# A change to a kernel

A Trainium2 kernel in Tile. Each change is traced through the code before it is run; then its result is given, and at the end why.

## The inputs

From the reference program:

~~~python
D_MODEL = 4096
BATCH = 1
SEQ = 256
DEPTH = 1
GRID_W = 64
CTX_LEN = 256
HEAD_DIM = 128
D_ATT = D_MODEL // 2
N_Q_HEADS = D_ATT // HEAD_DIM
N_KV_HEADS = N_Q_HEADS // 4
Q_PER_KV = N_Q_HEADS // N_KV_HEADS
D_KV = N_KV_HEADS * HEAD_DIM
D_LRU = D_MODEL // 2
LRU_BLOCKS = 16
LRU_BLOCK_DIM = D_LRU // LRU_BLOCKS
CONV_WIDTH = 4
CONV_PAD = (2, 1)
LRU_C = 8.0
ROPE_THETA = 10000.0
Q_BLOCK = 128
D_MIX = D_ATT + D_LRU
D_IN = D_ATT + 2 * D_KV + D_ATT + D_LRU + D_LRU
SPLITS = (D_ATT, D_ATT + D_KV, D_ATT + 2 * D_KV, 2 * D_ATT + 2 * D_KV, 2 * D_ATT + 2 * D_KV + D_LRU)
EPS = 1e-6
kernel_name = "hymba_rglru_gqa_dit_layer"
_drawn_inputs = setup_inputs
def setup_inputs(seed: int = 0) -> dict:
    key = jax.random.key(seed)
    ks = jax.random.split(key, 20)
    f32 = jnp.float32
    nrm = lambda k, shape, s: jax.random.normal(k, shape, f32) * s
    a0 = jax.random.uniform(ks[16], (DEPTH, 2, D_LRU), f32, 0.9, 0.999)
    a_base = a0 ** (1.0 / LRU_C)
    lam = jnp.log(a_base) - jnp.log1p(-a_base)
    return {
        "x": nrm(ks[0], (BATCH, SEQ, D_MODEL), 1.0),
        "c": nrm(ks[1], (BATCH, D_MODEL), 1.0),
        "ctx": nrm(ks[2], (BATCH, CTX_LEN, D_MODEL), 1.0),
        "c_ctx": nrm(ks[3], (D_MODEL,), 1.0),
        "w_ada": nrm(ks[4], (DEPTH, D_MODEL, 3 * D_MODEL), D_MODEL ** -0.5),
        "b_ada": nrm(ks[5], (DEPTH, 3 * D_MODEL), 0.01),
        "norm_w": 1.0 + nrm(ks[6], (DEPTH, D_MODEL), 0.01),
        "w_in": nrm(ks[7], (DEPTH, D_MODEL, D_IN), D_MODEL ** -0.5),
        "q_norm_w": 1.0 + nrm(ks[8], (DEPTH, HEAD_DIM), 0.01),
        "k_norm_w": 1.0 + nrm(ks[9], (DEPTH, HEAD_DIM), 0.01),
        "conv_w": nrm(ks[10], (DEPTH, CONV_WIDTH, D_LRU), CONV_WIDTH ** -0.5),
        "conv_b": nrm(ks[11], (DEPTH, D_LRU), 0.01),
        "lru_wa": nrm(ks[12], (DEPTH, 2, LRU_BLOCKS, LRU_BLOCK_DIM, LRU_BLOCK_DIM), LRU_BLOCK_DIM ** -0.5),
        "lru_ba": nrm(ks[13], (DEPTH, 2, D_LRU), 0.01),
        "lru_wx": nrm(ks[14], (DEPTH, 2, LRU_BLOCKS, LRU_BLOCK_DIM, LRU_BLOCK_DIM), LRU_BLOCK_DIM ** -0.5),
        "lru_bx": nrm(ks[15], (DEPTH, 2, D_LRU), 0.01),
        "lru_lambda": lam,
        "out_norm_att": 1.0 + nrm(ks[17], (DEPTH, D_ATT), 0.01),
        "out_norm_lru": 1.0 + nrm(ks[18], (DEPTH, D_LRU), 0.01),
        "w_out": nrm(ks[19], (DEPTH, D_MIX, D_MODEL), D_MIX ** -0.5),
    }
def setup_inputs(seed=0):
    import zlib
    import numpy as np
    out = dict(_drawn_inputs(seed))
    spreads = {}
    factors = {'b_ada': 4.221,
     'norm_w': 8.0,
     'q_norm_w': 8.0,
     'k_norm_w': 8.0,
     'conv_b': 8.0,
     'lru_ba': 64.0,
     'lru_bx': 64.0,
     'out_norm_att': 63.911,
     'out_norm_lru': 63.83}
    for name, (base, spread) in spreads.items():
        noise = np.random.default_rng([zlib.crc32(name.encode()), seed]).standard_normal(out[name].shape)
        drawn = base * np.exp(spread * noise) if base else spread * noise
        out[name] = __import__('jax').numpy.asarray(drawn.astype(out[name].dtype))
    for name, factor in factors.items():
        out[name] = (out[name] * factor).astype(out[name].dtype)
    return out
~~~

## The kernel

This version passes the check below. Parts that the changes do not touch are left out, as marked.

~~~python
import math
from contextlib import ExitStack
import concourse.bass as bass
import concourse.tile as tile
from concourse import mybir
from concourse._compat import with_exitstack
F32 = mybir.dt.float32
F32R = mybir.dt.float32r
AF = mybir.ActivationFunctionType
ALU = mybir.AluOpType
AX = mybir.AxisListType
D = 4096
SEQ = 256
CTX = 256
NT = SEQ + CTX
KT = D // 128
G = 4
NG = KT // G
HD = 128
NKV = 4
QPK = 4
NH = 16
D_ATT = 2048
D_KV = 512
D_LRU = 2048
NB = 16
EPS = 1e-6
C_Q, C_K, C_V, C_GA, C_XL, C_GL = 0, 2048, 2560, 3072, 5120, 7168
RAW = 6
MOD_V = 0
GATE_EVENTS = (28, 4, 4, 4, 4, 2, 2, 2, 2, 4, 4, 2, 0, 11, 11, 11, 11, 11, 11, 11, 5)
NCONST = 128 + 2 + 4 * 128
@with_exitstack
def kernel_body(
    ctx: ExitStack,
    tc: tile.TileContext,
    x: bass.AP,
    c: bass.AP,
    cx: bass.AP,
    c_ctx: bass.AP,
    w_ada: bass.AP,
    b_ada: bass.AP,
    norm_w: bass.AP,
# ... lines 44 to 54 left out
    out_norm_lru: bass.AP,
    w_out: bass.AP,
    consts: bass.AP,
    out: bass.AP,
):
    nc = tc.nc
    V, S, T = nc.vector, nc.scalar, nc.tensor
    cp = ctx.enter_context(tc.tile_pool(name="cp", bufs=1))
    h4 = ctx.enter_context(tc.tile_pool(name="h4", bufs=22))
    a8 = ctx.enter_context(tc.tile_pool(name="a8", bufs=6))
    rawp = ctx.enter_context(tc.tile_pool(name="rawp", bufs=RAW))
    hlp = ctx.enter_context(tc.tile_pool(name="hlp", bufs=6))
    lrp = ctx.enter_context(tc.tile_pool(name="lrp", bufs=4))
    t2p = ctx.enter_context(tc.tile_pool(name="t2p", bufs=4))
    gap = ctx.enter_context(tc.tile_pool(name="gap", bufs=1))
    smp = ctx.enter_context(tc.tile_pool(name="smp", bufs=2))
    drp = ctx.enter_context(tc.tile_pool(name="drp", bufs=1, space=bass.MemoryType.DRAM))
    psp = ctx.enter_context(tc.tile_pool(name="psp", bufs=8, space=bass.MemoryType.PSUM))
    ctx.enter_context(tc.manual_schedule())
    def h4t(shape, dt=F32):
        return h4.tile(shape, dt, tag="h4", name="h4t")
    def a8t(shape, dt=F32):
        return a8.tile(shape, dt, tag="a8", name="a8t")
    def t2t(shape, dt=F32):
        return t2p.tile(shape, dt, tag="t2", name="t2t")
    def lrt(shape, dt=F32):
        return lrp.tile(shape, dt, tag="lr", name="lrt")
    def bank():
        return psp.tile([128, 512], F32, tag="ps", name="ps")
    events = []
    def ev(fn, *loads):
        return (fn, loads)
    def play():
        loads = [l for _, ls in events for l in ls]
        tiles, nxt = [], 0
        for fn, ls in events:
            while nxt < len(loads) and len(tiles) < RAW:
                shape, src = loads[nxt]
                raw = rawp.tile(shape, F32, tag="raw", name="raw")
                nc.sync.dma_start(raw, src)
                tiles.append(raw)
                nxt += 1
            mine, tiles = tiles[: len(ls)], tiles[len(ls) :]
            fn(*mine)
    def skew(items, stages):
        out_ = []
        for t in range(len(items) + len(stages) - 1):
            def step(t=t):
                for s in reversed(range(len(stages))):
                    if 0 <= t - s < len(items):
                        stages[s](items[t - s])
            out_.append(ev(step))
        return out_
    def spread(steps, sides):
        total = sum(len(p) for _, p in steps)
        done = [0] * len(sides)
        at = 0
        for pre, pieces in steps:
            events.extend(pre)
            for p in pieces:
                events.append(p)
                at += 1
                for i, (lst, a, b) in enumerate(sides):
                    want = int(len(lst) * min(max((at / total - a) / (b - a), 0.0), 1.0) + 1e-6)
                    events.extend(lst[done[i] : want])
                    done[i] = max(want, done[i])
        for i, (lst, a, b) in enumerate(sides):
            events.extend(lst[done[i] :])
    con = cp.tile([128, 130], F32, name="con")
    ident = con[:, 0:128]
    sel = con[:, 128:130]
    epsc = cp.tile([128, 1], F32, name="epsc")
    ones_c = cp.tile([128, 1], F32, name="ones_c")
    par_t = lrt([128, 512])
    par = par_t[:, 0:384].rearrange("p (i n) -> p i n", i=3)
    cin = par_t[:, 384 : 384 + 2 * KT].rearrange("p (v k) -> p v k", v=2)
    nc.sync.dma_start(cin[:, 0, :], c[0].rearrange("(p k) -> p k", p=128))
    nc.sync.dma_start(cin[:, 1, :], c_ctx.rearrange("(p k) -> p k", p=128))
    sc32 = [lrt([128, KT // 2, 32]) for _ in range(2)]
    sc = cp.tile([128, 2, KT], F32, name="sc")
    tnh = smp.tile([128, 2, KT], F32, tag="cs", bufs=1, name="tnh")
    for i in range(2):
        V.memset(sc32[i], 0.0)
    V.memset(epsc, EPS)
    V.memset(ones_c, 1.0)
    V.memset(par, 0.0)
    S.activation(tnh, cin, AF.Tanh, scale=0.5)
    V.scalar_tensor_tensor(out=tnh, in0=tnh, scalar=1.0, in1=cin, op0=ALU.add, op1=ALU.mult)
    V.tensor_scalar_mul(sc, tnh, 0.5)
    for i in range(2):
        for v in range(2):
            V.tensor_copy(sc32[i][:, :, v], sc[:, v, KT // 2 * i : KT // 2 * i + KT // 2])
    root = cp.tile([128, 1], F32, name="root")
    S.activation(root, epsc, AF.Sqrt)
    parT = cp.tile([128, 3, 128], F32, name="parT")
# ... lines 150 to 155 left out
    lp = cp.tile([128, 2, 32], F32, name="lp")
    rope = cp.tile([128, 2, 2, 128], F32, name="rope")
    gT = cp.tile([128, KT], F32, name="gT")
    st = cp.tile([128, 4, NG], F32, name="st")
    rs = cp.tile([128, 4], F32, name="rs")
    xg, cg = [], []
    def load_stream(dst, src):
        for g in range(NG):
            a = h4t([128, 2, 512])
            nc.sync.dma_start(a, src[0, :, 512 * g : 512 * g + 512].rearrange("(t p) d -> p t d", p=128))
            dst.append(a)
    def load_first_params():
        nc.sync.dma_start(con, consts[:, 0:130])
        nc.sync.dma_start(par[0:96, 0, :], b_ada[0].rearrange("(j p) -> j p", p=128))
        nc.sync.dma_start(par[96:128, 0, :], norm_w[0].rearrange("(j p) -> j p", p=128))
    def load_params():
        nc.sync.dma_start(par[0:16, 1, :], out_norm_att[0].rearrange("(j p) -> j p", p=128))
        nc.sync.dma_start(par[16:32, 1, :], out_norm_lru[0].rearrange("(j p) -> j p", p=128))
        nc.sync.dma_start(par[32:48, 1, :], conv_b[0].rearrange("(j p) -> j p", p=128))
        nc.sync.dma_start(par[48:112, 1, :], conv_w[0].rearrange("k (j p) -> (k j) p", p=128))
        nc.sync.dma_start(par[112:113, 1, :], k_norm_w)
        nc.sync.dma_start(par[0:32, 2, :], lru_ba[0].rearrange("d (j p) -> (d j) p", p=128))
        nc.sync.dma_start(par[32:64, 2, :], lru_bx[0].rearrange("d (j p) -> (d j) p", p=128))
        nc.sync.dma_start(par[64:96, 2, :], lru_lambda[0].rearrange("d (j p) -> (d j) p", p=128))
    def row_stat(s, tiles, g):
        for t in range(2):
            j = t2t([128, 512])
            S.activation(j, tiles[g][:, t], AF.Square, accum_out=st[:, 2 * s + t, g : g + 1])
    def row_rstd(s):
        r = rs[:, 2 * s : 2 * s + 2]
        V.reduce_sum(out=r, in_=st[:, 2 * s : 2 * s + 2], axis=AX.X)
        S.activation(r, r, AF.Sqrt, bias=epsc, scale=1.0 / D)
        V.reciprocal(out=r, in_=r)
    def params(*rows):
        pp = bank()
        for i in rows:
            T.transpose(pp[:, 128 * i : 128 * i + 128], par[:, i, :], ident)
        V.tensor_copy(parT[:, rows[0] : rows[-1] + 1], pp[:, 128 * rows[0] : 128 * rows[-1] + 128].rearrange("p (i n) -> p i n", n=128))
        if rows[0] == 0:
            V.tensor_scalar_add(b_sc, b_sc, 1.0)
        else:
            V.tensor_scalar_mul(parT[:, 2, 0:64], parT[:, 2, 0:64], 0.5)
            V.tensor_scalar_mul(parT[:, 1, 0:32], parT[:, 1, 0:32], 0.5)
    def decay():
        tl = smp.tile([128, 4, 32], F32, tag="cs", bufs=1, name="tl")
# ... lines 201 to 206 left out
        V.tensor_tensor(out=tl[:, 2], in0=tl[:, 1], in1=tl[:, 1], op=ALU.mult)
        V.memset(tl[:, 3], 1.0 / 17.0)
        for k in (15, 13, 11, 9, 7, 5, 3, 1):
            V.tensor_tensor(out=tl[:, 3], in0=tl[:, 3], in1=tl[:, 2], op=ALU.mult)
            V.tensor_scalar_add(tl[:, 3], tl[:, 3], 1.0 / k)
        V.tensor_tensor(out=tl[:, 3], in0=tl[:, 3], in1=tl[:, 1], op=ALU.mult)
        V.tensor_scalar(out=tl[:, 0], in0=tl[:, 0], scalar1=0.0, scalar2=4.0, op0=ALU.max, op1=ALU.mult)
        V.scalar_tensor_tensor(out=lp[:, 0], in0=tl[:, 3], scalar=8.0, in1=tl[:, 0], op0=ALU.mult, op1=ALU.add)
        V.tensor_scalar_mul(lp[:, 1], lp[:, 0], -1.0)
    def rope_events(w):
        tabs = []
        def load():
            tab = lrt([128, 2, 2, 128])
            nc.sync.dma_start(tab.rearrange("p t f d -> p (t f d)"), consts[:, 130:642])
            tabs.append(tab)
            for t in range(2):
                nc.sync.dma_start(rope[:, t, 0], w.to_broadcast([128, 128]))
                rv = rope[:, t, 1].rearrange("p (a h f) -> p a h f", a=2, h=2)
                wv = w.rearrange("o (a h f) -> o a h f", a=2, h=2)
                for a in range(2):
                    for h in range(2):
                        nc.sync.dma_start(rv[:, a, h], wv[:, a, 1 - h].to_broadcast([128, 32]))
        def mul():
            V.tensor_tensor(out=rope, in0=rope, in1=tabs[0], op=ALU.mult)
        return [ev(load), ev(mul)]
    def mod_events(k0, nk, out_):
        n = 128 * nk
        step = 1024 // n
        quads = KT // 4
        evs = []
        for part, col0 in enumerate((128 * k0, D + 128 * k0)):
            on_v = MOD_V if part == 1 and nk == G else 0
            v_quads = [(quads * (2 * i + 1)) // (2 * on_v) for i in range(on_v)]
            p_quads = [q for q in range(quads) if q not in v_quads]
            src = w_ada[0, :, col0 : col0 + n].rearrange("(p k) n -> p k n", p=128)
            d = {}
            def on_vector(w, k, first, d=d, step=step, n=n):
                if first:
                    d["acc"] = [lrt([128, n]) for _ in range(2)]
                for v in range(2):
                    a = d["acc"][v]
                    for i in range(step):
                        s_ = sc[:, v, k + i : k + i + 1]
                        if first and i == 0:
                            V.tensor_scalar_mul(a, w[:, i], s_)
                        else:
                            V.scalar_tensor_tensor(out=a, in0=w[:, i], scalar=s_, in1=a, op0=ALU.mult, op1=ALU.add)
            def on_tensor(*ws, k, d=d, step=step, n=n, p_quads=p_quads):
                if k == 4 * p_quads[0]:
                    d["ps"] = bank()[:, 0:n]
                for i in range(step * len(ws)):
                    quad, q = divmod(k + i, 4)
                    T.matmul(
                        d["ps"][32 * q : 32 * q + 32, :],
                        sc32[(k + i) // (KT // 2)][:, (k + i) % (KT // 2)],
                        ws[i // step][:, i % step],
                        start=quad == p_quads[0],
# ... lines 264 to 266 left out
            k = 0
            while k < KT:
                quad = k // 4
                if quad in v_quads:
                    for kk in range(k, k + 4, step):
                        evs.append(ev(lambda w, kk=kk, f=on_vector, first=kk == 4 * v_quads[0]: f(w, kk, first),
                                      ([128, step, n], src[:, kk : kk + step])))
                    k += 4
                else:
                    m = max(4, step)
                    evs.append(ev(lambda *ws, k=k, f=on_tensor: f(*ws, k=k),
                                  *(([128, step, n], src[:, kk : kk + step]) for kk in range(k, k + m, step))))
                    k += m
            def row(d=d, n=n):
                r = t2t([128, n])
                S.copy(r, d["ps"])
                out_.append((r, d.get("acc")))
            if part == 0:
                evs.append(row)
            else:
                evs.append(row)
        return [e if isinstance(e, tuple) else ev(e) for e in evs]
    hx, hc = [None] * NG, [None] * NG
    abs_ = {}
    def coeff_events(k0, nk, rows):
        d = {}
        def sums():
            po = d["po"] = bank()
            for i, (row, acc) in enumerate(rows):
                for j in range(nk):
                    o, b = 8 * i + 2 * j, slice(128 * j, 128 * j + 128)
                    T.matmul(po[:, o : o + 2], row[:, b], sel, start=True, stop=acc is None, skip_group_check=True)
                    if acc is not None:
                        for v in range(2):
                            T.matmul(po[:, o + v : o + v + 1], acc[v][:, b], ones_c, start=False, stop=v == 1, skip_group_check=True)
        def fin():
            pv = d["po"][:, 0:16].rearrange("p (i j v) -> p i j v", i=2, v=2)[:, :, 0:nk]
            ab = smp.tile([128, 2, G, 2], F32, tag="ab", name="ab")[:, :, 0:nk]
            js = slice(k0, k0 + nk)
            V.tensor_tensor(out=ab[:, 0], in0=pv[:, 0], in1=b_sh[:, js].unsqueeze(2).to_broadcast([128, nk, 2]), op=ALU.add)
            V.tensor_tensor(out=ab[:, 1], in0=pv[:, 1], in1=b_sc[:, js].unsqueeze(2).to_broadcast([128, nk, 2]), op=ALU.add)
            V.tensor_tensor(out=ab[:, 1], in0=ab[:, 1], in1=nw[:, js].unsqueeze(2).to_broadcast([128, nk, 2]), op=ALU.mult)
            abs_[k0] = ab
        return [ev(sums), ev(fin)]
    def scale_rows(k0, nk, ss=(0, 1)):
        g, b = k0 // G, slice(128 * (k0 % G), 128 * (k0 % G + nk))
        for s in ss:
            xs = (xg, cg)[s][g]
            for t in range(2):
                S.activation(xs[:, t, b], xs[:, t, b], AF.Copy, scale=rs[:, 2 * s + t : 2 * s + t + 1])
    def prep_events(k0, nk, ss=(0, 1)):
        d = {}
        def turn(i):
            g, k = divmod(k0 + i, G)
            for s in ss:
                hh_ = (hx, hc)[s]
                if hh_[g] is None:
                    hh_[g] = [h4t([128, G, 256], F32R) for _ in range(2)]
            pt = d["pt", i] = bank()
            for s in ss:
                for t in range(2):
                    j = 2 * s + t
                    T.transpose(pt[:, 128 * j : 128 * j + 128], (xg, cg)[s][g][:, t, 128 * k : 128 * k + 128], ident)
        def modulate(i):
            g, k = divmod(k0 + i, G)
            ht = d["ht", i] = t2t([128, 2, 256])
            pt = d["pt", i]
            for s in ss:
                f = dict(scale=abs_[k0][:, 1, i, s : s + 1], bias=abs_[k0][:, 0, i, s : s + 1])
                S.activation(ht[:, s], pt[:, 256 * s : 256 * s + 256], AF.Identity, **f)
                S.activation((hx, hc)[s][g][0][:, k], pt[:, 256 * s : 256 * s + 256], AF.Identity, **f)
        def rest(i):
            g, k = divmod(k0 + i, G)
            for s in ss:
                hh = (hx, hc)[s][g]
                V.tensor_tensor(out=hh[1][:, k], in0=d["ht", i][:, s], in1=hh[0][:, k].bitcast(F32), op=ALU.subtract)
        return [ev(lambda: scale_rows(k0, nk, ss))] + skew(list(range(nk)), [turn, modulate, rest])
    units = []
    def unit(w_l, k0, kw, c0, cw):
        units.append(dict(load=([128, kw, cw], w_l[128 * k0 : 128 * (k0 + kw), c0 : c0 + cw].rearrange("(k p) n -> p k n", p=128))))
        return len(units) - 1
    def conv(u):
        if u >= len(units):
            return []
        shape, _ = units[u]["load"]
        def split(raw):
            hi = hlp.tile(shape, F32R, tag="hl", name="whi")
            lo = hlp.tile(shape, F32R, tag="hl", name="wlo")
            S.copy(hi, raw)
            V.tensor_tensor(out=lo, in0=raw, in1=hi.bitcast(F32), op=ALU.subtract)
            units[u]["hl"] = (hi, lo)
        return [ev(split, units[u]["load"])]
    def W(u, k, c, n):
        return tuple(p[:, k, c : c + n] for p in units[u]["hl"])
    accs = {}
    def acc_tile(name):
        if name not in accs:
            accs[name] = a8t([128, 4, 512])
        return accs[name]
    def accum(a, ps, k0):
        if k0 == 0:
            V.tensor_copy(a, ps)
        else:
            V.tensor_tensor(out=a, in0=ps, in1=a, op=ALU.add)
    pending = []
    def flush():
        for f in pending:
            f()
        pending.clear()
    def piece(mms, done=None):
        def go():
            mms()
            flush()
            if done is not None:
                pending.append(done)
        return ev(go)
    def kv_pieces(u, k0, nk, cw, c0, s, parts):
        hh_ = (hx, hc)[s]
        out_ = []
# ... lines 386 to 401 left out
            def done(d=d, name=name, cb=cb):
                accum(acc_tile(name)[:, 2 * s : 2 * s + 2, cb : cb + 256], d["ps"].rearrange("p (t n) -> p t n", t=2), k0)
# ... lines 404 to 406 left out
                def both(mms=mms):
                    mms(0)
                    mms(1)
# ... lines 410 to 412 left out
        out_ = []
        for pr in pairs:
            d = {}
            def mms(i0, i1, d=d, pr=pr):
                if i0 == 0:
                    d["ps"] = bank()
                for i in range(i0, i1):
                    g, k = divmod(k0 + i, G)
                    for z in range(3):
                        for j, (cc, b, s) in enumerate(pr):
                            hi, lo = (p[:, k] for p in (hx, hc)[s][g])
                            wh, wl = W(u, i, cc, 128)
                            a, b_ = ((wh, hi), (wh, lo), (wl, hi))[z]
                            f, e = i == 0 and z == 0 and j == 0, i == nk - 1 and z == 2 and j == 1
                            T.matmul(d["ps"][:, 256 * j : 256 * j + 256], a, b_, start=f, stop=e, skip_group_check=True)
            def done(d=d, pr=pr):
                b, s = pr[0][1:]
                a = acc_tile(f"l{b // 4}")
                if pr[0][2] != pr[1][2]:
                    accum(a[:, b % 4], d["ps"], k0)
                else:
                    accum(a[:, b % 4 : b % 4 + 2, 256 * s : 256 * s + 256], d["ps"].rearrange("p (b t) -> p b t", b=2), k0)
# ... lines 435 to 441 left out
    for k0, nk in groups:
# ... lines 443 to 446 left out
        )
    def group_steps(gi, ss):
        k0, nk = groups[gi]
        cw = 1024 // nk
# ... lines 451 to 465 left out
    def with_conv(steps, ahead=2):
        return [(conv(u + ahead), pieces) for u, pieces in steps]
# ... lines 468 to 471 left out
    def first_loads():
        load_first_params()
        load_stream(xg, x)
    events.append(ev(load_first_params))
    events.extend(first[:2])
    events.append(ev(lambda: load_stream(xg, x)))
    events.extend(first[2:5])
    events.append(ev(lambda: (load_stream(cg, cx), load_params())))
    events.extend(first[5:])
    events.append(ev(lambda: params(0)))
    events.extend(rows_ev)
    events.extend(coeff_events(*groups[0], rows0))
    for g in range(NG):
        events.append(ev(lambda g=g: row_stat(0, xg, g)))
    events.append(ev(lambda: row_rstd(0)))
    events.extend(prep_events(*groups[0], (0,)))
    for u in range(3):
        events.extend(conv(u))
    spread([([], p) for _, p in group_steps(0, (0,))], [([ev(lambda g=g: row_stat(1, cg, g)) for g in range(NG)], 0.0, 1.0)])
    events.append(ev(flush))
    events.append(ev(lambda: row_rstd(1)))
    events.extend(prep_events(*groups[0], (1,)))
    gate_q = []
    for gi, gr in enumerate(groups):
        sides = []
        if gi + 1 < len(groups):
            nxt = groups[gi + 1]
            rows = []
# ... lines 500 to 502 left out
        if gi == 1:
            sides.append(([ev(lambda: (params(1, 2), decay()))] + rope_events(k_norm_w), 0.2, 1.0))
        if gi == len(groups) - 1:
            sides.append((gate_q, 0.0, 1.0))
        if gi == 0:
            st0 = group_steps(0, (1,))
            spread([([], st0[0][1]), (conv(3), st0[1][1]), (conv(4), st0[2][1])], sides)
        elif gi == len(groups) - 1:
            last_group = (group_steps(gi, (0, 1)), sides)
        else:
            spread(with_conv(group_steps(gi, (0, 1))), sides)
    def gate_events(j):
        d = {}
        src = w_ada[0, :, 2 * D + 512 * j : 2 * D + 512 * j + 512].rearrange("(p k) n -> p k n", p=128)
        def mul(w, k):
            if k == 0:
                d["acc"] = gap.tile([128, 512], F32, tag="ga", name="gacc")
            for i in range(2):
                s_ = sc[:, 0, k + i : k + i + 1]
                if k + i == 0:
                    V.tensor_scalar_mul(d["acc"], w[:, i], s_)
                else:
                    V.scalar_tensor_tensor(out=d["acc"], in0=w[:, i], scalar=s_, in1=d["acc"], op0=ALU.mult, op1=ALU.add)
        def sums():
            d["pg"] = bank()
            for i in range(4):
                T.matmul(d["pg"][:, i : i + 1], d["acc"][:, 128 * i : 128 * i + 128], ones_c, start=True, stop=True)
        def fin():
            V.tensor_tensor(out=gT[:, 4 * j : 4 * j + 4], in0=d["pg"][:, 0:4], in1=b_ga[:, 4 * j : 4 * j + 4], op=ALU.add)
        return [ev(lambda w, k=k: mul(w, k), ([128, 2, 512], src[:, k : k + 2])) for k in range(0, KT, 2)] + [ev(sums), ev(fin)]
    gate_all = [e for j in range(8) for e in gate_events(j)]
    gate_at = [0]
    def gate_some(i):
        a = gate_at[0]
        gate_at[0] = a + GATE_EVENTS[i]
        return gate_all[a : gate_at[0]]
    gate_q.extend(gate_some(0))
    q_units = [[[unit(w_in[0], G * g + 2 * h, 2, C_Q + 512 * j, 512) for h in range(2)] for g in range(NG)] for j in range(4)]
    def gate_units(c0):
        return [[[unit(w_in[0], G * g, G, c0 + 512 * j + 256 * h, 256) for h in range(2)] for g in range(NG)] for j in range(4)]
    ga_units, gl_units = gate_units(C_GA), gate_units(C_GL)
    o_units = [[[unit(w_out[0], G * g + 2 * h, 2, 512 * j, 512) for h in range(2)] for g in range(NG)] for j in range(8)]
    spread(with_conv(last_group[0]), last_group[1])
    xl_d = drp.tile([4, 128, 4, 512], F32, name="xl_d")
    def spill():
        for i in range(4):
            nc.sync.dma_start(xl_d[i], accs[f"l{i}"])
            accs[f"l{i}"] = None
    def rows_steps(us, left, done):
        ps = []
        steps = []
        for g in range(NG):
            for h in range(2):
                u = us[g][h]
                def mms(t, u=u, g=g, h=h):
                    if g == 0 and h == 0:
                        ps.append(bank())
                    tk = slice(128 * t, 128 * t + 128)
                    for i in range(2):
                        hi, lo = (p[:, 2 * h + i, tk] for p in left[g])
                        wh, wl = W(u, i, 0, 512)
                        f, e = g == 0 and h == 0 and i == 0, g == NG - 1 and h == 1 and i == 1
                        T.matmul(ps[t], hi, wh, start=f, stop=False)
                        T.matmul(ps[t], hi, wl, start=False, stop=False)
                        T.matmul(ps[t], lo, wh, start=False, stop=e)
                end = g == NG - 1 and h == 1
                steps.append([u, [
                    piece(lambda mms=mms: mms(0), (lambda: done(0, ps)) if end else None),
                    piece(lambda mms=mms: mms(1), (lambda: done(1, ps)) if end else None),
                ]])
        return steps
    def cols_steps(us, done):
        ps = []
        steps = []
        for g in range(NG):
            for h in range(2):
                u = us[g][h]
                def mms(m, u=u, g=g, h=h):
                    if g == 0 and m == 0:
                        ps.append(bank())
                    o = ps[h][:, 256 * m : 256 * m + 256]
                    for k in range(G):
                        hi, lo = (p[:, k] for p in hx[g])
                        wh, wl = W(u, k, 128 * m, 128)
                        f, e = g == 0 and k == 0 and m == 0, g == NG - 1 and k == G - 1 and m == 1
                        T.matmul(o, wh, hi, start=f, stop=False, skip_group_check=True)
                        T.matmul(o, wh, lo, start=False, stop=False, skip_group_check=True)
                        T.matmul(o, wl, hi, start=False, stop=e, skip_group_check=True)
                end = g == NG - 1
                steps.append([u, [
                    piece(lambda mms=mms: mms(0)),
                    piece(lambda mms=mms: mms(1), (lambda h=h: done(h, ps[h])) if end else None),
                ]])
        return steps
    def norm_cols(ss):
        S.activation(ss, ss, AF.Sqrt, bias=epsc, scale=1.0 / HD)
        V.reciprocal(out=ss, in_=ss)
    def sum_squares(src, ss):
        for n in range(4):
            j = t2t([128, 128])
            S.activation(j, src[:, n], AF.Square, accum_out=ss[:, n : n + 1])
    def scale_heads(src, ss, dst):
        V.tensor_tensor(out=dst, in0=src, in1=ss.unsqueeze(2).to_broadcast([128, 4, 128]), op=ALU.mult)
    def rotate(a, t):
        o = t2t([128, 4, 128])
        av = a.rearrange("p n (a h f) -> p n a h f", a=2, h=2)
        ov = o.rearrange("p n (a h f) -> p n a h f", a=2, h=2)
        sv = rope[:, t, 1].rearrange("p (a h f) -> p a h f", a=2, h=2)
        for ax in range(2):
            for h in range(2):
                V.tensor_tensor(
                    out=ov[:, :, ax, h], in0=av[:, :, ax, 1 - h],
                    in1=sv[:, ax, h].unsqueeze(1).to_broadcast([128, 4, 32]), op=ALU.mult,
                )
        V.tensor_tensor(out=a, in0=a, in1=rope[:, t, 0].unsqueeze(1).to_broadcast([128, 4, 128]), op=ALU.mult)
        V.tensor_tensor(out=a, in0=a, in1=o, op=ALU.add)
    res = {}
    def key_events():
        d = {}
        def kv(t):
            return accs["k"][:, t].rearrange("p (n d) -> p n d", n=4)
        def start():
            d["ss"] = smp.tile([128, 4, 4], F32, tag="ss", name="ss")
            for t in range(4):
                sum_squares(kv(t), d["ss"][:, t])
        def norm():
            norm_cols(d["ss"])
        def mul(t):
            scale_heads(kv(t), d["ss"][:, t], kv(t))
            if t < 2:
                rotate(kv(t), t)
        def turn(t):
            d["pt", t] = bank()
            for n in range(4):
                T.transpose(d["pt", t][:, 128 * n : 128 * n + 128], kv(t)[:, n], ident)
        def put(t):
            if t == 0:
                res["kT"] = a8t([128, 4, 512])
            dst = res["kT"][:, :, 128 * t : 128 * t + 128]
            src = d["pt", t].rearrange("p (n k) -> p n k", n=4)
            if t < 2:
                S.copy(dst, src)
            else:
                S.activation(dst, src, AF.Copy, scale=kwc)
        return [ev(start), ev(norm)] + skew([0, 1, 2, 3], [mul, turn, put])
    att = [None, None]
    scale = HD ** -0.5
    def q_head_events(j, ps):
        d = {}
        def pv(t):
            return ps[t].rearrange("p (n d) -> p n d", n=4)
        def start():
            d["ss"] = smp.tile([128, 4, 4], F32, tag="ss", name="ss")
            for t in range(2):
                sum_squares(pv(t), d["ss"][:, t])
        def norm():
            norm_cols(d["ss"][:, 0:2])
        def mul():
            d["aa"] = [t2t([128, 4, 128]) for _ in range(2)]
            for t in range(2):
                scale_heads(pv(t), d["ss"][:, t], d["aa"][t])
        def turn(t):
            d["pt", t] = bank()
            for n in range(4):
                T.transpose(d["pt", t][:, 128 * n : 128 * n + 128], d["aa"][t][:, n], ident)
        def put(t):
            if t == 0:
                res["qT"] = h4t([128, 4, 256])
            S.copy(res["qT"][:, :, 128 * t : 128 * t + 128], d["pt", t].rearrange("p (n k) -> p n k", n=4))
        return [ev(start), ev(norm), ev(mul)] + skew([0, 1], [lambda t: rotate(d["aa"][t], t), turn, put])
    def attend_events(kv):
        d = {}
        def scores(it):
            b, h = it
            if it == (0, 0) and kv % 2 == 0:
                att[kv // 2] = a8t([128, 8, 256])
            d["sc", it] = bank()
            T.matmul(d["sc", it], res["qT"][:, h, 128 * b : 128 * b + 128], res["kT"][:, kv], start=True, stop=True)
        def softmax(it):
            mx = d["mx", it] = smp.tile([128, 2], F32, tag="mx", bufs=3, name="mx")
            V.reduce_max(out=mx[:, 0:1], in_=d["sc", it], axis=AX.X)
            V.tensor_scalar_mul(mx[:, 0:1], mx[:, 0:1], -scale)
            p = d["p", it] = t2t([128, 512])
            S.activation(p, d["sc", it], AF.Exp, bias=mx[:, 0:1], scale=scale, accum_out=mx[:, 1:2])
        def weigh(it):
            mx = d["mx", it]
            V.reciprocal(out=mx[:, 1:2], in_=mx[:, 1:2])
            V.tensor_scalar_mul(d["p", it], d["p", it], mx[:, 1:2])
        def turn(it):
            pt = d["pt", it] = bank()
            for k in range(4):
                T.transpose(pt[:, 128 * k : 128 * k + 128], d["p", it][:, 128 * k : 128 * k + 128], ident)
        def put(it):
            b, h = it
            if h % 2 == 0:
                d["pT", b, h // 2] = h4t([128, 4, 2, 128])
            S.copy(d["pT", b, h // 2][:, :, h % 2], d["pt", it].rearrange("p (k q) -> p k q", k=4))
        def values(it):
            b, h = it
            if h % 2 == 0:
                return
            i = h // 2
            if i == 0:
                d["po", b] = bank()
            for k in range(4):
                T.matmul(
                    d["po", b][:, 256 * i : 256 * i + 256], accs["v"][:, k, 128 * kv : 128 * kv + 128],
                    d["pT", b, i][:, k].rearrange("p h q -> p (h q)"), start=i == 0 and k == 0, stop=i == 1 and k == 3,
                    skip_group_check=True,
                )
        def keep(it):
            b, h = it
            if h != 3:
                return
            po = d["po", b].rearrange("p (h q) -> p h q", h=4)
            S.copy(att[kv // 2][:, 4 * (kv % 2) : 4 * (kv % 2) + 4, 128 * b : 128 * b + 128], po)
            sm = post[:, 1024 + 512 * b : 1024 + 512 * b + 512]
            if kv == 0:
                S.activation(sm, d["po", b], AF.Square)
            else:
                d["sq", b] = t2t([128, 512])
                S.activation(d["sq", b], d["po", b], AF.Square)
        def gather(it):
            b, h = it
            if h == 3 and kv > 0:
                sm = post[:, 1024 + 512 * b : 1024 + 512 * b + 512]
                V.tensor_tensor(out=sm, in0=sm, in1=d["sq", b], op=ALU.add)
        return skew([(b, h) for b in range(2) for h in range(4)], [scores, softmax, weigh, turn, put, values, keep, gather])
    def rstd_att_events():
        d = {}
        def sums():
            d["ps"] = bank()
            for b in range(2):
                for h in range(4):
                    T.matmul(
                        d["ps"][:, 128 * b : 128 * b + 128], ones, post[:, 1024 + 512 * b + 128 * h : 1024 + 512 * b + 128 * h + 128],
                        start=b == 0 and h == 0, stop=b == 1 and h == 3, skip_group_check=True,
                    )
        return [ev(sums), ev(lambda: rstd(d["ps"][:, 0:256], D_ATT, r_att))]
    def rstd(ps, n, r):
        S.activation(r, ps, AF.Sqrt, bias=epsc, scale=1.0 / n)
        V.reciprocal(out=r, in_=r)
    lru = [None, None]
    lw = {}
    def lru_load(n):
        if n >= NB:
            return
        wg = lrt([128, 2, 2, 128])
        for z, wz in enumerate((lru_wa, lru_wx)):
            nc.sync.dma_start(wg[:, :, z], wz[0, :, n].rearrange("d i j -> i d j"))
        xin = lrt([128, 2, 256])
        nc.sync.dma_start(xin, xl_d[n // 4, :, n % 4].rearrange("p (s t) -> p s t", s=2))
        lw[n] = wg, xin
    def lru_events(n):
        d = {}
        nn = slice(n, n + 1)
        def conv1():
            if n % 8 == 0:
                lru[n // 8] = a8t([128, 8, 256])
            wg, xin = lw[n]
            u = d["u"] = lrt([128, 2, 256])
            S.activation(u, xin, AF.Identity, scale=cvw[2][:, nn], bias=cvb[:, nn])
            for k, (a, b) in ((1, (slice(1, 256), slice(0, 255))), (0, (slice(2, 256), slice(0, 254))), (3, (slice(0, 255), slice(1, 256)))):
                V.scalar_tensor_tensor(out=u[:, :, a], in0=xin[:, :, b], scalar=cvw[k][:, nn], in1=u[:, :, a], op0=ALU.mult, op1=ALU.add)
        def uf():
            return d["u"].rearrange("p s t -> p (s t)")
        def gate(r, z):
            d["g", z] = bank()
            T.matmul(d["g", z], lw[n][0][:, r, z], uf(), start=True, stop=True)
        def q(r):
            return slice(16 * r + n, 16 * r + n + 1)
        def tha(r):
            S.activation(d["TH"][:, r], d["g", 0], AF.Tanh, scale=0.5, bias=hba[:, q(r)])
        def thx(r):
            S.activation(d["TI"][:, r], d["g", 1], AF.Tanh, scale=0.5, bias=hbx[:, q(r)])
            S.activation(d["A"][:, r], d["TH"][:, r], AF.Exp, scale=lp[:, 1, q(r)], bias=lp[:, 1, q(r)])
            S.activation(d["TH"][:, r], d["TH"][:, r], AF.Tanh, scale=lp[:, 0, q(r)], bias=lp[:, 0, q(r)])
        def square(r):
            d["sq"] = t2t([128, 512])
            S.activation(d["sq"], d["A"][:, r], AF.Square)
        def gain(r):
            V.scalar_tensor_tensor(out=d["TH"][:, r], in0=d["sq"], scalar=1.0, in1=d["TH"][:, r], op0=ALU.add, op1=ALU.mult)
        def s2():
            gate(0, 0)
        def s3():
            d["A"], d["TH"], d["TI"] = (h4t([128, 2, 512]) for _ in range(3))
            tha(0)
            gate(0, 1)
        def s4():
            thx(0)
            gate(1, 0)
        def s5():
            lru_load(n + 1)
            square(0)
            tha(1)
            gate(1, 1)
        def s6():
            gain(0)
            thx(1)
            square(1)
        def s7():
            gain(1)
            V.scalar_tensor_tensor(
                out=d["TI"], in0=d["TI"], scalar=1.0, in1=uf().unsqueeze(1).to_broadcast([128, 2, 512]), op0=ALU.add, op1=ALU.mult
            )
        def s8():
            S.activation(d["TH"], d["TH"], AF.Sqrt, scale=0.25)
        def s9():
            V.tensor_tensor(out=d["TI"], in0=d["TI"], in1=d["TH"], op=ALU.mult)
        def s10():
            A, B, H = d["A"], d["TI"], d["TH"]
            for r in range(2):
                cs, xs = ((slice(256, 512), slice(0, 256)), (slice(511, 255, -1), slice(255, None, -1)))[r]
                last = slice(511, 512) if r == 0 else slice(256, 257)
                V.tensor_tensor_scan(out=H[:, r, cs], data0=A[:, r, cs], data1=B[:, r, cs], initial=0.0, op0=ALU.mult, op1=ALU.add)
                V.tensor_tensor_scan(out=H[:, r, xs], data0=A[:, r, xs], data1=B[:, r, xs], initial=H[:, r, last], op0=ALU.mult, op1=ALU.add)
        def s11():
            o = lru[n // 8][:, n % 8]
            V.tensor_tensor(out=o, in0=d["TH"][:, 0, 0:256], in1=d["TH"][:, 1, 0:256], op=ALU.add)
            if n == 0:
                S.activation(sm_l, o, AF.Square)
            else:
                d["sq"] = t2t([128, 256])
                S.activation(d["sq"], o, AF.Square)
        def s12():
            if n:
                V.tensor_tensor(out=sm_l, in0=sm_l, in1=d["sq"], op=ALU.add)
        return [ev(f) for f in (conv1, s2, s3, s4, s5, s6, s7, s8, s9, s10, s11, s12)]
    def rstd_lru_events():
        d = {}
        def sums():
            d["ps"] = bank()
            T.matmul(d["ps"][:, 0:256], ones, sm_l, start=True, stop=True)
        return [ev(sums), ev(lambda: rstd(d["ps"][:, 0:256], D_LRU, r_lru))]
    def gate_done(j, dst, onw):
        def done(h, ps):
            for m in range(2):
                o = ps[:, 256 * m : 256 * m + 256]
                sg = t2t([128, 256])
                n = 4 * j + 2 * h + m
                S.activation(sg, o, AF.Tanh, scale=0.5)
                V.scalar_tensor_tensor(out=sg, in0=sg, scalar=1.0, in1=o, op0=ALU.add, op1=ALU.mult)
                a = dst[n // 8][:, n % 8]
                V.scalar_tensor_tensor(out=a, in0=a, scalar=onw[:, n : n + 1], in1=sg, op0=ALU.mult, op1=ALU.mult)
        return done
    mh = [None] * 8
    def mixed_events(r):
        def src():
            return (att + lru)[r // 2][:, 4 * (r % 2) : 4 * (r % 2) + 4]
        def mul():
            rb = (r_att if r < 4 else r_lru).unsqueeze(1).to_broadcast([128, 4, 256])
            V.tensor_tensor(out=src(), in0=src(), in1=rb, op=ALU.mult)
        def high():
            mh[r] = h4t([128, 4, 256], F32R), h4t([128, 4, 256], F32R)
            S.copy(mh[r][0], src())
        def low():
            V.tensor_tensor(out=mh[r][1], in0=src(), in1=mh[r][0].bitcast(F32), op=ALU.subtract)
        return [ev(mul), ev(high), ev(low)]
    post_t = []
    class Post:
        def __getitem__(self, i):
            return post_t[0][i]
    post = Post()
    def make_post():
        post_t.append(a8t([128, 2048]))
        V.memset(ones, 1.0)
    class Late:
        pass
    def start_post():
        nonlocal ones, r_att, r_lru, sm_l
        t = a8t([128, 2048])
        post_t.append(t)
        ones, r_att, r_lru, sm_l = t[:, 0:128], t[:, 128:384], t[:, 384:640], t[:, 640:896]
        V.memset(ones, 1.0)
    ones = r_att = r_lru = sm_l = None
    lru_all = [e for n in range(NB) for e in lru_events(n)]
    n_lru = len(lru_all)
    cuts = [n_lru * i // 9 for i in range(10)]
    def lru_some(i):
        return lru_all[cuts[i] : cuts[i + 1]]
    q_ps = []
    att_side = []
    for j in range(4):
        hold = []
        sides = [(gate_some(1 + j), 0.0, 1.0)]
        if j == 0:
            sides.append(([ev(spill)] + key_events() + [ev(start_post)] + rope_events(q_norm_w) + [ev(lambda: lru_load(0))], 0.05, 0.9))
        else:
            sides.append((att_side, 0.0, 1.0))
            sides.append((lru_some(j - 1), 0.0, 1.0))
        def q_done(t, ps, hold=hold):
            if t == 0:
                hold.extend(ps)
        spread(with_conv(rows_steps(q_units[j], hx, q_done)), sides)
        class Ps:
            def __init__(self, h):
                self.h = h
            def __getitem__(self, t):
                return self.h[t]
# ... lines 902 to 920 left out
    def out_events(j, d):
        def load():
            d["xr"] = a8t([128, 2, 512])
            nc.sync.dma_start(d["xr"], x[0, :, 512 * j : 512 * j + 512].rearrange("(t p) d -> p t d", p=128))
        def turn():
            d["pg"] = bank()
            for i in range(4):
                n = 4 * j + i
                T.matmul(d["pg"][:, 128 * i : 128 * i + 128], gT[:, n : n + 1].to_broadcast([128, 128]), ident, start=True, stop=True)
        def put():
            d["gb"] = t2t([128, 512])
            S.copy(d["gb"], d["pg"])
        return [ev(load), ev(turn), ev(put)]
    for j in range(8):
        d = {}
        def o_done(t, ps, j=j, d=d):
            o = t2t([128, 512])
            V.tensor_tensor(out=o, in0=ps[t], in1=d["gb"], op=ALU.mult)
            V.tensor_tensor(out=d["xr"][:, t], in0=d["xr"][:, t], in1=o, op=ALU.add)
            stores.append(lambda: nc.sync.dma_start(out[0, 128 * t : 128 * t + 128, 512 * j : 512 * j + 512], d["xr"][:, t]))
# ... lines 941 to 944 left out
        def store():
            for f in stores:
                f()
            stores.clear()
# ... lines 949 to 953 left out
_INS = ["x", "c", "ctx", "c_ctx", "w_ada", "b_ada", "norm_w", "w_in", "q_norm_w", "k_norm_w", "conv_w", "conv_b",
        "lru_wa", "lru_ba", "lru_wx", "lru_bx", "lru_lambda", "out_norm_att", "out_norm_lru", "w_out"]
_OUTS = [((1, 256, 4096), "float32")]
# ... lines 957 to 969 left out
    tab = np.stack([full_c.reshape(2, 128, 128), full_s.reshape(2, 128, 128)], axis=1)
    con[:, 130:642] = tab.transpose(2, 0, 1, 3).reshape(128, 512)
    return con
def kernel(**inputs):
# ... lines 974 to 980 left out
    for name in _INS + ["shape_consts"]:
        a = _np.ascontiguousarray(inputs[name] if name in inputs else _shape_constants())
        arrays[f"in_{name}_dram"] = a
        args.append(nc.dram_tensor(f"in_{name}_dram", a.shape, _mybir.dt.from_np(a.dtype), kind="ExternalInput").ap())
    for i, (shape, dtype) in enumerate(_OUTS):
        dt = _mybir.dt.from_np(_np.dtype(dtype))
        args.append(nc.dram_tensor(f"out_{i}_dram", shape, dt, kind="ExternalOutput").ap())
# ... lines 988 to 993 left out
~~~

## The check

Each version is built for the chip and then run in the instruction-level simulator with its race detector on. The run must end, and the outputs must be finite and agree with the reference within bounds. A version can fail by a data race, a semaphore race, a deadlock, NaN or inf, wrong values, a read of memory that it has not written, or a refusal by the build. The simulator fills memory that was never written with NaN and refuses most reads of bytes that still belong to an earlier tile. Tile gives a tile its slot at its first write; tiles of one tag take their slots in the order in which the code first writes them, while other ready work may be reordered; a deadlock over slots is found when the kernel is built.

## Change 1, to the kernel above

~~~diff
--- before.py
+++ after.py
@@ -64,7 +64,7 @@
     a8 = ctx.enter_context(tc.tile_pool(name="a8", bufs=6))
     rawp = ctx.enter_context(tc.tile_pool(name="rawp", bufs=RAW))
     hlp = ctx.enter_context(tc.tile_pool(name="hlp", bufs=6))
-    lrp = ctx.enter_context(tc.tile_pool(name="lrp", bufs=4))
+    lrp = ctx.enter_context(tc.tile_pool(name="lrp", bufs=1))
     t2p = ctx.enter_context(tc.tile_pool(name="t2p", bufs=4))
     gap = ctx.enter_context(tc.tile_pool(name="gap", bufs=1))
     smp = ctx.enter_context(tc.tile_pool(name="smp", bufs=2))
@@ -77,8 +77,8 @@
         return a8.tile(shape, dt, tag="a8", name="a8t")
     def t2t(shape, dt=F32):
         return t2p.tile(shape, dt, tag="t2", name="t2t")
-    def lrt(shape, dt=F32):
-        return lrp.tile(shape, dt, tag="lr", name="lrt")
+    def lrt(shape, tag):
+        return lrp.tile(shape, F32, tag=tag, name="lr_" + tag, bufs=2 if tag == "wg" else 1)
     def bank():
         return psp.tile([128, 512], F32, tag="ps", name="ps")
     events = []
@@ -96,15 +96,19 @@
                 nxt += 1
             mine, tiles = tiles[: len(ls)], tiles[len(ls) :]
             fn(*mine)
-    def skew(items, stages):
+    def skew(items, stages, every=1, at=None):
+        at = at or list(range(len(stages)))
         out_ = []
-        for t in range(len(items) + len(stages) - 1):
+        for t in range(every * (len(items) - 1) + at[-1] + 1):
             def step(t=t):
-                for s in reversed(range(len(stages))):
-                    if 0 <= t - s < len(items):
-                        stages[s](items[t - s])
+                for f, a in reversed(list(zip(stages, at))):
+                    i, r = divmod(t - a, every)
+                    if r == 0 and 0 <= i < len(items):
+                        f(items[i])
             out_.append(ev(step))
         return out_
+    def idle(n):
+        return [ev(lambda: None) for _ in range(n)]
     def spread(steps, sides):
         total = sum(len(p) for _, p in steps)
         done = [0] * len(sides)
@@ -125,12 +129,12 @@
     sel = con[:, 128:130]
     epsc = cp.tile([128, 1], F32, name="epsc")
     ones_c = cp.tile([128, 1], F32, name="ones_c")
-    par_t = lrt([128, 512])
+    par_t = lrt([128, 512], "xin")
     par = par_t[:, 0:384].rearrange("p (i n) -> p i n", i=3)
     cin = par_t[:, 384 : 384 + 2 * KT].rearrange("p (v k) -> p v k", v=2)
     nc.sync.dma_start(cin[:, 0, :], c[0].rearrange("(p k) -> p k", p=128))
     nc.sync.dma_start(cin[:, 1, :], c_ctx.rearrange("(p k) -> p k", p=128))
-    sc32 = [lrt([128, KT // 2, 32]) for _ in range(2)]
+    sc32 = [lrt([128, KT // 2, 32], "wg") for _ in range(2)]
     sc = cp.tile([128, 2, KT], F32, name="sc")
     tnh = smp.tile([128, 2, KT], F32, tag="cs", bufs=1, name="tnh")
     for i in range(2):
@@ -216,7 +220,7 @@
     def rope_events(w):
         tabs = []
         def load():
-            tab = lrt([128, 2, 2, 128])
+            tab = lrt([128, 2, 2, 128], "u")
             nc.sync.dma_start(tab.rearrange("p t f d -> p (t f d)"), consts[:, 130:642])
             tabs.append(tab)
             for t in range(2):
@@ -242,7 +246,7 @@
             d = {}
             def on_vector(w, k, first, d=d, step=step, n=n):
                 if first:
-                    d["acc"] = [lrt([128, n]) for _ in range(2)]
+                    d["acc"] = [lrt([128, n], t) for t in ("xin", "u")]
                 for v in range(2):
                     a = d["acc"][v]
                     for i in range(step):
@@ -530,7 +534,13 @@
         def fin():
             V.tensor_tensor(out=gT[:, 4 * j : 4 * j + 4], in0=d["pg"][:, 0:4], in1=b_ga[:, 4 * j : 4 * j + 4], op=ALU.add)
         return [ev(lambda w, k=k: mul(w, k), ([128, 2, 512], src[:, k : k + 2])) for k in range(0, KT, 2)] + [ev(sums), ev(fin)]
-    gate_all = [e for j in range(8) for e in gate_events(j)]
+    gate_all = []
+    late = []
+    for j in range(8):
+        g_ = gate_events(j)
+        gate_all += g_[:1] + late[:1] + g_[1:2] + late[1:] + g_[2:16]
+        late = g_[16:]
+    gate_all += late
     gate_at = [0]
     def gate_some(i):
         a = gate_at[0]
@@ -644,7 +654,7 @@
                 S.copy(dst, src)
             else:
                 S.activation(dst, src, AF.Copy, scale=kwc)
-        return [ev(start), ev(norm)] + skew([0, 1, 2, 3], [mul, turn, put])
+        return [ev(start), ev(norm)] + skew([0, 1, 2, 3], [mul, turn, put], every=3, at=[0, 2, 3])
     att = [None, None]
     scale = HD ** -0.5
     def q_head_events(j, ps):
@@ -657,19 +667,18 @@
                 sum_squares(pv(t), d["ss"][:, t])
         def norm():
             norm_cols(d["ss"][:, 0:2])
-        def mul():
-            d["aa"] = [t2t([128, 4, 128]) for _ in range(2)]
-            for t in range(2):
-                scale_heads(pv(t), d["ss"][:, t], d["aa"][t])
+        def mul(t):
+            d["aa", t] = t2t([128, 4, 128])
+            scale_heads(pv(t), d["ss"][:, t], d["aa", t])
         def turn(t):
             d["pt", t] = bank()
             for n in range(4):
-                T.transpose(d["pt", t][:, 128 * n : 128 * n + 128], d["aa"][t][:, n], ident)
+                T.transpose(d["pt", t][:, 128 * n : 128 * n + 128], d["aa", t][:, n], ident)
         def put(t):
             if t == 0:
                 res["qT"] = h4t([128, 4, 256])
             S.copy(res["qT"][:, :, 128 * t : 128 * t + 128], d["pt", t].rearrange("p (n k) -> p n k", n=4))
-        return [ev(start), ev(norm), ev(mul)] + skew([0, 1], [lambda t: rotate(d["aa"][t], t), turn, put])
+        return [ev(start), ev(norm)] + skew([0, 1], [mul, lambda t: rotate(d["aa", t], t), turn, put], at=[0, 1, 3, 4]) + idle(1)
     def attend_events(kv):
         d = {}
         def scores(it):
@@ -727,7 +736,7 @@
             if h == 3 and kv > 0:
                 sm = post[:, 1024 + 512 * b : 1024 + 512 * b + 512]
                 V.tensor_tensor(out=sm, in0=sm, in1=d["sq", b], op=ALU.add)
-        return skew([(b, h) for b in range(2) for h in range(4)], [scores, softmax, weigh, turn, put, values, keep, gather])
+        return skew([(b, h) for b in range(2) for h in range(4)], [scores, softmax, weigh, turn, put, values, keep, gather], every=2, at=[0, 1, 2, 4, 5, 6, 7, 8])
     def rstd_att_events():
         d = {}
         def sums():
@@ -747,10 +756,10 @@
     def lru_load(n):
         if n >= NB:
             return
-        wg = lrt([128, 2, 2, 128])
+        wg = lrt([128, 2, 2, 128], "wg")
         for z, wz in enumerate((lru_wa, lru_wx)):
             nc.sync.dma_start(wg[:, :, z], wz[0, :, n].rearrange("d i j -> i d j"))
-        xin = lrt([128, 2, 256])
+        xin = lrt([128, 2, 256], "xin")
         nc.sync.dma_start(xin, xl_d[n // 4, :, n % 4].rearrange("p (s t) -> p s t", s=2))
         lw[n] = wg, xin
     def lru_events(n):
@@ -760,7 +769,7 @@
             if n % 8 == 0:
                 lru[n // 8] = a8t([128, 8, 256])
             wg, xin = lw[n]
-            u = d["u"] = lrt([128, 2, 256])
+            u = d["u"] = lrt([128, 2, 256], "u")
             S.activation(u, xin, AF.Identity, scale=cvw[2][:, nn], bias=cvb[:, nn])
             for k, (a, b) in ((1, (slice(1, 256), slice(0, 255))), (0, (slice(2, 256), slice(0, 254))), (3, (slice(0, 255), slice(1, 256)))):
                 V.scalar_tensor_tensor(out=u[:, :, a], in0=xin[:, :, b], scalar=cvw[k][:, nn], in1=u[:, :, a], op0=ALU.mult, op1=ALU.add)
@@ -828,6 +837,15 @@
             if n:
                 V.tensor_tensor(out=sm_l, in0=sm_l, in1=d["sq"], op=ALU.add)
         return [ev(f) for f in (conv1, s2, s3, s4, s5, s6, s7, s8, s9, s10, s11, s12)]
+    def lru_order():
+        evs = [lru_events(n) for n in range(NB)]
+        out_ = [evs[0][0]] + idle(2)
+        for n in range(NB):
+            out_ += evs[n][1:8]
+            if n + 1 < NB:
+                out_ += [evs[n + 1][0]]
+            out_ += evs[n][8:]
+        return out_
     def rstd_lru_events():
         d = {}
         def sums():
@@ -875,7 +893,7 @@
         ones, r_att, r_lru, sm_l = t[:, 0:128], t[:, 128:384], t[:, 384:640], t[:, 640:896]
         V.memset(ones, 1.0)
     ones = r_att = r_lru = sm_l = None
-    lru_all = [e for n in range(NB) for e in lru_events(n)]
+    lru_all = lru_order()
     n_lru = len(lru_all)
     cuts = [n_lru * i // 9 for i in range(10)]
     def lru_some(i):
~~~

### Trace

1. The hunks in order.
   - `lrp` goes from 4 shared slots to 1 by default. `lrt` takes a tag: "wg" has 2 slots, "xin" and "u" have 1 each.
   - `skew` gains `every` and `at`, and `idle` is new.
   - `par_t` takes "xin", `sc32` takes "wg", the rope table takes "u", and the accumulators of `on_vector` take "xin" and "u".
   - `gate_all` is re-ordered through `late`; this touches pool `gap`, tag "ga", and one PSUM bank per `sums`.
   - The key, query and attention skews get new spacing, and `aa` becomes two tiles made one at a time (tag "t2").
   - `lru_load` and `conv1` use the tags "wg", "xin" and "u".
   - `lru_order` moves `conv1` of block n+1 behind `s8` of block n.

2. Space of `lrp`. Before there were 4 slots of 2 KiB. Now there are 2 + 1 + 1 slots, and every shape (`[128, 512]`, `[128, 16, 32]`, `[128, 2, 2, 128]`, `[128, 2, 256]`) is 2 KiB per partition. The total is the same.

3. Early holders of the tags. Does the "xin" tile of `lru_load(0)` collide with `par_t`? The last printed reader of `par` is `params(1, 2)` in the side list of `gi == 1`, and `lru_load(0)` is in the side list of the first q phase, later. The two `sc32` tiles fill "wg" and are last read by the mod matmuls, which also come before the q phases. The rope table in "u" is read once by `mul`, one event after its load. `MOD_V = 0` makes `v_quads` empty, so `on_vector` never runs and asks for no slot.

4. LRU order. Block n=0: `conv1(0)` writes "u", two idles follow, then `evs[0][1:8]`, which is s2 to s8, then `conv1(1)`. The readers of u(0) are the gate matmuls in s2 to s5 and `uf()` in s7, all emitted before `conv1(1)`. `lru_load(1)` in s5 needs "xin", whose block-0 tile was last read in `conv1(0)`. "wg" has two slots, so while wg(1) is written wg(0) is still readable by `gate(1, 1)`; wg(2) in s5 of block 1 takes wg(0)'s slot, last read in s5 of block 0. A middle block (n=8) repeats this, and n=15 skips the load by `n >= NB`. The list has 194 entries, and `cuts[9]` is 194. This hunk is ordered in code.

5. The new skews. With `every=3, at=[0, 2, 3]` for keys, the trip t=3 runs `put(0)` and then `mul(1)`; the last trip is t=12 with `put(3)`. For q heads, `at=[0, 1, 3, 4]`: t=0 `mul(0)`, t=1 `rotate(0)` then `mul(1)`, t=2 `rotate(1)`, t=3 `turn(0)`, t=4 `put(0)` and `turn(1)`, t=5 `put(1)`. Each `d["aa", t]` is written before it is read. Attention has 2·7 + 8 + 1 = 23 trips. A `p` tile lives from its softmax at 2i+1 to its turn at 2i+4, so two live at once; with `sq` between keep and gather and one LRU `sq`, at most four "t2" tiles are held by these sides. Whether `sg` of `gate_done` meets that peak depends partly on lines left out (902 to 920).

6. `gate_all`. Each `gate_events(j)` returns 16 mul events, then `sums` and `fin`. For j=0 the list gets muls at indices 0 to 15, and `late = [sums0, fin0]`. For j=1 it gets `g_[:1]` (mul k=0) at 16, `sums0` at 17, mul k=2 at 18, `fin0` at 19, and the rest at 20 to 33. For j=2: mul k=0 at 34, `sums1` at 35, mul k=4-byte pair k=2 at 36, `fin1` at 37. The length stays 144, which is the total of 8 × 18.

7. Correction of wording in step 6: index 36 is simply the mul with k=2 for j=2. The dictionary `d` is private to each j, so `sums1` reads acc 1, not acc 2; wrong values by name confusion are excluded.

8. Slots of "ga". The question is whether acc 2 can be written before acc 1 is released. The code makes it with `d["acc"] = gap.tile([128, 512], F32, tag="ga", name="gacc")` at k == 0 and writes it at once with `V.tensor_scalar_mul(d["acc"], w[:, i], s_)`. The pool is `tc.tile_pool(name="gap", bufs=1)`, untouched. Acc 1's last reader is `T.matmul(d["pg"]..., d["acc"]..., ones_c, ...)` in `sums1`, now emitted after that write. Before the change `sums` stood ahead of the next mul, so the one slot was free in program order. Now the vector write needs a release that depends on a tensor instruction emitted later.

9. Could the tensor queue reach `sums1` on its own while VectorE waits? `gate_some(0)` takes 28 entries and `gate_some(1)` takes 4, so `gate_some(2)` is indices 32 to 35, used in q phase j=1. That phase has 8 × 2 units of two pieces, 32 pieces. `spread` releases int(4·at/32): index 34 after piece 24 and index 35 after piece 32. Between them lie pieces 25 to 32. Their matmuls read `wlo`, written by `V.tensor_tensor(out=lo, ...)` in `conv(u + 2)`, two units (four pieces) ahead. Pieces 29 and 30 need the split issued ahead of piece 25, which is emitted after the blocked write. ScalarE/VectorE queues are strict FIFO and TensorE's MATMULs run in program order, as the Trainium skill states in its PSUM page. So VectorE waits at mul(j=2, k=0) for `sums1`; `sums1` stands behind matmuls that wait for `lo`; `lo` stands behind the blocked write. That is a cycle under the written order.

10. Does scheduling freedom break it? The body enters `tc.manual_schedule()`, which points to the written order being kept. If instead other ready work were pulled forward, `sums1` could be hoisted and the slot freed. The first crossing, indices 16 and 17 in the last projection group, already has the inversion: a slot is requested while its holder's last reader has not been issued, so a build that assigns the slot in order stops there.

11. Weighing. The LRU, rope and skew changes close by their order. The slot inversion on "ga" is met first, at mul(j=1, k=0) before `sums0`, and recurs for every j up to 7, with a full engine cycle shown for j=2. No race follows from it, because the release guards the bytes. The forecast is a deadlock over the single `gacc` slot, probably found at build time.

Verdict before the run: it deadlocks (chance of passing: 6 in 100).

### Result

The version deadlocked.

~~~text
DeadlockException: Deadlock detected!
Tile gacc_8833 (needed by I-8834, InstTensorScalarPtr from kernel.py::527) is waiting for a slot of tag 'ga' of pool 'gap' (bufs=1); all of that tag's slots are held by gacc_7696.
Tile raw_8836 (needed by I-8837, InstDMACopy from kernel.py::94) is waiting for a slot of tag 'raw' (without tag= or offset=, a tile's tag is its name) of pool 'rawp' (bufs=6); all of that tag's slots are held by raw_8650, raw_8675, raw_8689, raw_8727, raw_8771, raw_8806.
If the tiles on a line above must be live at the same time, raise bufs= for their tag or give some of them another tag.
  line 1006, in kernel: with _tile.TileContext(nc) as tc:
~~~

## Trying a fix

Steps 8 and 11 found this: gacc_8833, needed by I-8834 at line 527, waits for the one "ga" slot held by gacc_7696. The `raw` line is prefetch queued behind it. This repair puts `sums` before the next accumulator's first write; a second 2 KiB slot risks overflowing SBUF.

~~~diff
--- before.py
+++ after.py
@@ -539,5 +539,5 @@
     for j in range(8):
         g_ = gate_events(j)
-        gate_all += g_[:1] + late[:1] + g_[1:2] + late[1:] + g_[2:16]
+        gate_all += late[:1] + g_[:1] + late[1:] + g_[1:16]
         late = g_[16:]
     gate_all += late
~~~

Each `sums` now precedes the next `gap` tile's first write, so the slot's last reader is already emitted. `fin` still stands one multiply behind `sums`, and the list keeps 144 entries. Attention's score, transpose and output banks, two LRU gate banks, two projection banks and `pg` make eight at worst, exactly the pool. The remaining risk is a "t2" or bank peak that left-out lines raise; the printed counts make passing likelier. Chance of passing: 77 in 100.

The patched version passed the check.

The run confirms that putting each `sums` ahead of the next accumulator's first write cures the deadlock; it was not run on a chip. The patch gives up the multiply between the last `mul` and `sums`. "`fin` still stands one multiply behind `sums`" fails for j=7, where they stand at indices 142 and 143 with nothing between. The eight-bank count is not proven by the pass.

## Why change 1 failed

The rule is that a slot is given at a tile's first write, and only after the last access of its previous holder, here the reader in `sums`. Whether that reader can be reached follows from the written order, kept here by `tc.manual_schedule()`, and the message shows that it was not. Before the change `[e for j in range(8) for e in gate_events(j)]` protected the single slot, since every `sums` preceded the next `mul`.

On a chip. The build stops while the instructions are being ordered, so no program exists and nothing reaches a chip.

The trace in hindsight. One sentence is probably false: step 10 says that a build which assigns the slot in order stops at indices 16 and 17. Steps 8 and 9 decided the verdict, and their counts hold: indices 34 and 35, released after pieces 24 and 32.

The ids lie 1137 apart, likely too far for accumulators 0 and 1, whose first writes are 16 gate events apart inside one group's phase. They fit accumulators 1 and 2, on which step 9 worked its circle. Step 11 rightly placed the first inversion at j=1, but an inversion alone need not stop the build: TensorE can still reach `sums` if nothing ahead of it needs work behind the blocked write.

Step 10 left open whether `sums` could be pulled forward; the failing run settles that it was not. Step 5's "t2" peak and step 3's last readers rest partly on left-out lines; the patched version passed with those parts of the change kept.

To carry over. When a change delays a tile's last reader past the first write of the next tile of its tag, compare the tag's `bufs` with that tag's tiles then live: with one slot under a manual schedule, emit the reader before the next first write, or show that its engine can reach it without any work behind that write, or raise `bufs=` for the tag where space allows.
